# A change to a kernel

A Trainium2 kernel in Tile for eight cores. Each change is traced through the code before it is run; then its result is given, and at the end why.

## The inputs

From the reference program:

~~~python
D_MODEL = 1024
BATCH = 1
SEQ = 128
DEPTH = 1
DEC_BATCH = 1
DEC_SEQ = 512
PAST_LEN = 128
GRID_W = 64
N_DIFF_HEADS = 4
DIFF_HEAD_DIM = 64
ATT_WIDTH = N_DIFF_HEADS * 2 * DIFF_HEAD_DIM
N_FOURIER_GROUPS = 4
FOURIER_GROUP_DIM = 128
FOURIER_WIDTH = N_FOURIER_GROUPS * FOURIER_GROUP_DIM
MIX_WIDTH = ATT_WIDTH + FOURIER_WIDTH
IN_WIDTH = 3 * ATT_WIDTH + FOURIER_WIDTH
ROPE_BASE = 10000.0
Q_BLOCK = 128
N_PEER_HEADS = 8
PEER_KEY_DIM = 256
N_KEYS = 128
N_EXPERTS = N_KEYS * N_KEYS
PEER_TOPK = 16
TOKEN_BLOCK = 128
EPS = 1e-6
kernel_name = "hybrid_diffattn_fnet_peer_dit_step"
_drawn_inputs = setup_float32
def setup_float32(seed: int = 0) -> dict:
    key = jax.random.key(0)
    ks = jax.random.split(key, 24)
    f32 = jnp.float32
    nrm = lambda k, shp, sc: jax.random.normal(k, shp, f32) * sc
    D = D_MODEL
    cshape = (DEC_BATCH, DEPTH, PAST_LEN, N_DIFF_HEADS, 2 * DIFF_HEAD_DIM)
    return {
        "x_prompt": nrm(ks[0], (BATCH, SEQ, D), 1.0),
        "x_sample": nrm(ks[1], (DEC_BATCH, DEC_SEQ, D), 1.0),
        "cache_k": nrm(ks[2], cshape, 1.0),
        "cache_v": nrm(ks[3], cshape, 1.0),
        "c": nrm(ks[4], (DEC_BATCH, D), 1.0),
        "c_ctx": nrm(ks[5], (D,), 1.0),
        "w_mod": nrm(ks[6], (DEPTH, D, 6 * D), D ** -0.5),
        "b_mod": nrm(ks[7], (DEPTH, 6 * D), 0.01),
        "norm1_g": 1.0 + nrm(ks[8], (DEPTH, D), 0.05),
        "w_in": nrm(ks[9], (DEPTH, D, IN_WIDTH), D ** -0.5),
        "lam_q1": nrm(ks[10], (DEPTH, DIFF_HEAD_DIM), 0.1),
        "lam_k1": nrm(ks[11], (DEPTH, DIFF_HEAD_DIM), 0.1),
        "lam_q2": nrm(ks[12], (DEPTH, DIFF_HEAD_DIM), 0.1),
        "lam_k2": nrm(ks[13], (DEPTH, DIFF_HEAD_DIM), 0.1),
        "subln_g": 1.0 + nrm(ks[14], (DEPTH, 2 * DIFF_HEAD_DIM), 0.05),
        "w_fourier": nrm(ks[15], (DEPTH, N_FOURIER_GROUPS, FOURIER_GROUP_DIM, FOURIER_GROUP_DIM), FOURIER_GROUP_DIM ** -0.5),
        "w_out": nrm(ks[16], (DEPTH, MIX_WIDTH, D), MIX_WIDTH ** -0.5),
        "norm2_g": 1.0 + nrm(ks[17], (DEPTH, D), 0.05),
        "w_query": nrm(ks[18], (DEPTH, D, N_PEER_HEADS * PEER_KEY_DIM), D ** -0.5),
        "sub_keys": nrm(ks[19], (DEPTH, N_PEER_HEADS, 2, N_KEYS, PEER_KEY_DIM // 2), (PEER_KEY_DIM // 2) ** -0.5),
        "expert_u": nrm(ks[20], (DEPTH, N_EXPERTS, D), D ** -0.5),
        "expert_v": nrm(ks[21], (DEPTH, N_EXPERTS, D), 0.5),
        "final_g": 1.0 + nrm(ks[22], (D,), 0.05),
    }
def setup_float32(seed=0):
    import zlib
    import numpy as np
    out = dict(_drawn_inputs(seed))
    spreads = {}
    factors = {'lam_q1': 5.712}
    for name, (base, spread) in spreads.items():
        noise = np.random.default_rng([zlib.crc32(name.encode()), seed]).standard_normal(out[name].shape)
        drawn = base * np.exp(spread * noise) if base else spread * noise
        out[name] = __import__('jax').numpy.asarray(drawn.astype(out[name].dtype))
    for name, factor in factors.items():
        out[name] = (out[name] * factor).astype(out[name].dtype)
    return out
def setup_inputs():
    return {k: jnp.asarray(v).astype(jnp.bfloat16) for k, v in setup_float32(0).items()}
~~~

## The kernel

This version passes the check below. Parts that the changes do not touch are left out, as marked.

~~~python
import numpy as np
import concourse.bass as bass
from concourse import mybir
from concourse.kernels.custom_comms.mesh import tile_mesh_einops_device
BF = mybir.dt.bfloat16
F32 = mybir.dt.float32
I32 = mybir.dt.int32
U16 = mybir.dt.uint16
A = mybir.AluOpType
ACT = mybir.ActivationFunctionType
AX = mybir.AxisListType
ALL = [list(range(8))]
EPS = 1e-6
LAM_INIT = 0.2
CORE8 = ("core_a", "core_b", "hbm")
CORE4 = ("core_a", "core_b")
def input_shard_spec():
    return {
        "w_mod": (None, None, CORE8),
        "b_mod": (None, CORE8),
        "cache_k": (None, None, None, CORE4, None),
        "cache_v": (None, None, None, CORE4, None),
        "w_fourier": (None, CORE4, None, None),
        "w_query": (None, None, CORE8),
        "sub_keys": (None, CORE8, None, None, None),
        "expert_u": (None, CORE8, None),
        "expert_v": (None, CORE8, None),
    }
def _bf(a):
    import ml_dtypes
    return np.ascontiguousarray(np.asarray(a, np.float64).astype(np.float32).astype(ml_dtypes.bfloat16))
# ... lines 32 to 60 left out
def kernel(tc, ins, outs):
# ... lines 62 to 68 left out
    d_x1 = [nc.dram_tensor(f"x1_rows{i}", [80, 512], F32) for i in range(2)]
    V, S, G, T, SP = nc.vector, nc.scalar, nc.gpsimd, nc.tensor, nc.sync
    ET = mybir.EngineType
    def act(out, in_, func, **k):
        return S.activation(out, in_, func, **k)
    def gate(dma, after):
        tc.add_manual_dep(dma.ins, after.ins.name, mybir.DependencyInfo(mybir.DependencyClass.Sync, mybir.DependencyReason.DATA), reason="order loads behind an exchange")
    import contextlib
    es = contextlib.ExitStack()
    with es:
# ... lines 79 to 82 left out
        def big(name):
            return psA.tile([128, 2, 512], F32, name=name, tag="big")
        def small(shape, dt, name):
            return psB.tile(shape, dt, name=name, tag="small")
        UT = pers.tile([128, 8, 2048], BF, name="UT", tag="ut")
        big32 = pers.tile([128, 16, 1024], BF, name="big32", tag="wq")
        wq = pers.tile([128, 8, 256], BF, name="wqs")
        cst = pers.tile([128, 512], BF, name="cst")
# ... lines 91 to 94 left out
        skT = pers.tile([128, 2, 128], BF, name="skT")
        modall = pers.tile([128, 48, 2], F32, name="modall")
        vecT = pers.tile([128, 31], F32, name="vecT")
        g2c = pers.tile([64, 3, 256], BF, name="g2c")
        ones4 = pers.tile([64, 64], F32, name="ones4")
        x1 = pers.tile([80, 1024], F32, name="x1")
        nhalf = pers.tile([128, 1], F32, name="nhalf")
        lam = pers.tile([128, 1], F32, name="lam")
        iof = pers.tile([128, 128, 16], BF, name="iof")
        io4 = pers.tile([128, 512], I32, name="io4")
        acA = pers.tile([128, 3, 640], BF, name="acA")
        qTs = pers.tile([128, 2, 640], BF, name="qTs")
        h2 = [pers.tile([128, 4, 80], BF, name=f"h2_{i}") for i in range(2)]
        h2a = [pers.tile([128, 8, 4, 80], BF, name=f"h2a_{i}") for i in range(2)]
        def rstd(out, ss, n, tmp):
            V.tensor_scalar(tmp, ss, 1.0 / n, EPS, op0=A.mult, op1=A.add)
            G.tensor_tensor(out, tmp, nhalf[0:out.shape[0], :], op=A.pow)
        with tc.sbuf_pool(name="front", bufs=1) as fr, tc.sbuf_pool(name="fr2", bufs=2) as fr2:
            f0cm = tc.sbuf_pool(name="f0", bufs=1)
            f0 = f0cm.__enter__()
            cc = f0.tile([128, 2, 8], BF, name="cc")
            wm = f0.tile([128, 8, 768], BF, name="wm")
            wmv = ins["w_mod"][0].rearrange("(p j) c -> p j c", j=8)
            def load_wm(q):
                SP.dma_start(out=wm[:, :, 256 * q:256 * q + 256], in_=wmv[:, :, 256 * q:256 * q + 256])
# ... lines 120 to 130 left out
            warm = f0.tile([128, 1], F32, name="warm")
            act(warm[:], nhalf[:], ACT.Tanh)
            vec = f0.tile([25, 128], BF, name="vec")
            vecb = f0.tile([6, 128], BF, name="vecb")
# ... lines 135 to 139 left out
            lq = fr.tile([1, 4, 64], BF, name="lq")
            for i, n in enumerate(("lam_q1", "lam_k1", "lam_q2", "lam_k2")):
                G.dma_start(out=lq[:, i, :], in_=ins[n][0:1, :])
            one1 = fr.tile([1, 128], F32, name="one1")
            V.memset(one1[:], 1.0)
            xt = f0.tile([128, 5, 1024], BF, name="xt")
# ... lines 146 to 155 left out
            wi = fr.tile([128, 8, 4, 128], BF, name="wi")
# ... lines 157 to 160 left out
            rp = fr.tile([128, 2, 512], BF, name="rp")
# ... lines 162 to 164 left out
            ck = fr.tile([128, 128], BF, name="ck")
            cv = fr.tile([128, 128], BF, name="cv")
            SP.dma_start(out=ck[:], in_=ins["cache_k"][0, 0, :, 0, :])
            SP.dma_start(out=cv[:], in_=ins["cache_v"][0, 0, :, 0, :])
            wf = fr.tile([128, 128], BF, name="wf")
            SP.dma_start(out=wf[:], in_=ins["w_fourier"][0, 0])
            DT = fr.tile([128, 4, 2, 256], BF, name="DT")
            SP.dma_start(out=DT[:, 0:2], in_=d_dft[bass.ds(sh, 1), bass.ds(sh * 256, 256)].rearrange("o (a p) k t -> p (o a) (k t)", p=128))
            SP.dma_start(out=DT[:, 2:4], in_=d_dft[bass.ds(sh, 1), bass.ds(oh * 256, 256)].rearrange("o (a p) k t -> p (o a) (k t)", p=128))
            DP = fr.tile([128, 2, 64], BF, name="DP")
# ... lines 175 to 177 left out
            UN = [big32[:, a, :] for a in range(16)]
            def load_u(a):
                return SP.dma_start(out=big32[:, a:a + 2, :], in_=uv[:, a:a + 2, :])
            load_u(0)
            load_u(2)
            xo = fr.tile([80, 1024], BF, name="xo")
            skn = fr.tile([128, 2, 128], BF, name="skn")
            G.iota(io4[:], pattern=[[0, 4], [1, 128]], base=0, channel_multiplier=0)
            iow = fr.tile([128, 128], I32, name="iow")
            G.iota(iow[:], pattern=[[1, 128]], base=0, channel_multiplier=0)
            th = f0.tile([128, 2, 8], F32, name="th")
            act(th[:], cc[:], ACT.Tanh, scale=0.5)
            V.tensor_scalar(th[:], th[:], 0.5, 0.5, op0=A.mult, op1=A.add)
            sf = f0.tile([128, 2, 8], F32, name="sf")
            V.tensor_tensor(sf[:], th[:], cc[:], op=A.mult)
            sc = f0.tile([128, 8, 4], BF, name="sc")
# ... lines 194 to 196 left out
            xT = fr.tile([128, 8, 768], BF, name="xT")
            ss = fr.tile([128, 5], F32, name="ss")
            rs = fr.tile([128, 5], F32, name="rs")
            rt = fr.tile([128, 5], F32, name="rt")
            cols = {0: (0, 128), 1: (128, 256), 2: (384, 512), 3: (512, 640), 4: (256, 384)}
            order = (0, 1, 4, 2, 3)
            XN = {}
            def norm_a(t):
                junk = f0.tile([128, 1024], BF, name="junk", bufs=2)
                act(junk[:], xt[:, t, :], ACT.Square, accum_out=ss[:, t:t + 1])
            def norm_r(t):
                rstd(rs[:, t:t + 1], ss[:, t:t + 1], 1024, rt[:, t:t + 1])
            def norm_b(t):
                xn = f0.tile([128, 1024], BF, name="xn", bufs=2)
                V.tensor_scalar(xn[:], xt[:, t, :], rs[:, t:t + 1], None, op0=A.mult)
                pt = small([128, 8, 128], BF, "pxt")
                for d in range(8):
                    T.transpose(pt[:, d, :], xn[:, d * 128:(d + 1) * 128], ident)
                XN[t] = pt
            def norm_c(t, eng=None):
                a, b = cols[t]
                (S.copy if eng is S else V.tensor_copy)(xT[:, :, a:b], XN[t][:])
# ... lines 219 to 221 left out
            def warm_pe(n, width=512):
                pwm = big("pwm")
                for _ in range(n):
                    T.matmul(pwm[:, 0, 0:width], ident, cst[:, 0:width], start=True, stop=True)
# ... lines 226 to 232 left out
            modc = f0.tile([128, 12], F32, name="modc")
# ... lines 234 to 242 left out
            A1 = fr.tile([128, 8, 2], F32, name="A1")
            hT = xT
            def modulate(d, lo, hi, c, eng):
                o = hT[:, d, lo:hi]
                if eng is S:
                    act(o, o, ACT.Identity, scale=A1[:, d, c:c + 1], bias=modall[:, d, c:c + 1])
                else:
                    eng.tensor_scalar(o, o, A1[:, d, c:c + 1], modall[:, d, c:c + 1], op0=A.mult, op1=A.add)
            lj = fr.tile([1, 2, 64], F32, name="lj")
            ld = fr.tile([1, 2], F32, name="ld")
# ... lines 253 to 266 left out
            norm_c(1)
            V.tensor_scalar(A1[:], modall[:, 8:16, :], 1.0, None, op0=A.add)
            V.tensor_tensor(A1[:], A1[:], vecT[:, 0:8].unsqueeze(2).broadcast_to([128, 8, 2]), op=A.mult)
            norm_b(2)
# ... lines 271 to 273 left out
            for d in range(8):
                modulate(d, 0, 256, 1, S if d % 2 else V)
                modulate(d, 256, 384, 0, G if d % 2 else (S if d % 4 else V))
            kT = fr.tile([128, 768], BF, name="kT")
            pkA = big("pkA")
            pkB = big("pkB")
            pq = small([128, 320], F32, "pq")
            for d in range(8):
                T.matmul(pkA[:, 0, 0:384], wi[:, d, 1, :], hT[:, d, 0:384], start=(d == 0), stop=(d == 7))
# ... lines 283 to 286 left out
            kraw = fr.tile([128, 2, 256], BF, name="kraw")
            qT = fr.tile([128, 320], BF, name="qT")
            qraw = fr.tile([128, 256], BF, name="qraw")
# ... lines 290 to 293 left out
            modulate(4, 384, 640, 1, G)
            S.copy(kraw[:, 0, :], pkA[:, 0, 0:256])
            modulate(5, 384, 640, 1, V)
            modulate(6, 384, 640, 1, V)
            act(qraw[:], pq[:, 0:256], ACT.Copy, scale=0.125)
            modulate(7, 384, 640, 1, G)
            S.copy(kT[:, 384:512], pkA[:, 0, 256:384])
            V.tensor_scalar(qT[:, 256:320], pq[:, 256:320], 0.125, None, op0=A.mult)
            vfs = fr.tile([128, 5, 256], BF, name="vfs")
            kvp = fr.tile([64, 256], BF, name="kvp")
            wi3 = wi[:].rearrange("p a f c -> p a (f c)")
            PVF = {}
            def vf(t):
                a, b = cols[t]
                lo = 256 if t < 4 else 128
                pvf = small([128, 512], F32, "pvf")
                for d in range(8):
                    T.matmul(pvf[:, lo:512], hT[:, d, a:b], wi3[:, d, lo:512], start=(d == 0), stop=(d == 7))
                PVF[t] = pvf
            def vfc(t):
                S.copy(vfs[:, t, :], PVF[t][:, 256:512])
                if t == 4:
                    S.copy(kvp[:], PVF[t][0:64, 128:384])
            PU = {}
            def utile(a, eng):
                if a not in PU:
                    pu = PU[a] = small([128, 8, 128], BF, "pu")
                    for d in range(8):
                        T.transpose(pu[:, d, :], UN[a][:, d * 128:(d + 1) * 128], ident)
                if eng is None:
                    return
                pu = PU[a]
                return (V.tensor_copy if eng == "v" else G.tensor_copy if eng == "g" else S.copy)(UT[:, :, a * 128:a * 128 + 128], pu[:])
            sb = fr.tile([128, 8, 2, 40], BF, name="sb")
            NQ = {0: 128, 1: 128, 2: 64}
            NK = {0: 640, 1: 640, 2: 128}
            VB = {0: [cv[:]] + [vfs[:, t, 0:128] for t in range(4)], 2: [vfs[:, 4, 0:128]]}
            VB[1] = VB[0]
            MX, EE, ZZ, RR, PS, WT, PO, AN, SO, RO, TM = ({} for _ in range(11))
            for i in range(3):
                MX[i] = fr.tile([128, 2], F32, name=f"mx{i}")
                ZZ[i] = fr.tile([128, 2], F32, name=f"zz{i}")
                RR[i] = fr.tile([128, 2], F32, name=f"rr{i}")
                SO[i] = fr.tile([128, 1], F32, name=f"so{i}")
                RO[i] = fr.tile([128, 1], F32, name=f"ro{i}")
                TM[i] = fr.tile([128, 1], F32, name=f"tm{i}")
            def scores(i, m):
                r = slice(64 * m, 64 * m + 64)
                if i == 2:
                    p = small([128, 128], F32, "psp")
                    T.matmul(p[0:64, :], qT[r, 256:320], kT[r, 384:512], start=True, stop=True)
                    PS[i, m, "v"] = p[0:64, :]
                else:
                    p = big("ps")
                    q = qT[r, i * 128:i * 128 + 128]
                    T.matmul(p[:, 0, 0:320], q, kT[r, 0:320], start=True, stop=True)
                    T.matmul(p[:, 1, 0:64], q, kT[r, 320:384], start=True, stop=True)
                    T.matmul(p[:, 1, 64:320], q, kT[r, 512:768], start=True, stop=True)
                    PS[i, m, "v"] = p[:, :, 0:320]
            def smax(i, m):
                p = PS[i, m, "v"]
                n = NQ[i]
                V.tensor_reduce(MX[i][0:n, m:m + 1], p, axis=AX.XY if len(p.shape) == 3 else AX.X, op=A.max, negate=True)
            def sexp(i, m):
                p = PS[i, m, "v"]
                n = NQ[i]
                e = fr2.tile([128, 640], BF, name=f"e{m}")
                ev = e[0:n, 0:NK[i]]
                if len(p.shape) == 3:
                    ev = ev.rearrange("p (a b) -> p a b", a=2)
                act(ev, p, ACT.Exp, bias=MX[i][0:n, m:m + 1], accum_out=ZZ[i][0:n, m:m + 1])
                EE[i, m] = e
            def sw(i):
                n, k = NQ[i], NK[i]
                V.reciprocal(RR[i][0:n, 1:2], ZZ[i][0:n, 1:2])
                V.tensor_scalar(RR[i][0:n, 0:1], ZZ[i][0:n, 0:1], lam[0:n, :], RR[i][0:n, 1:2], op0=A.mult, op1=A.mult)
                G.tensor_scalar(RR[i][0:n, 1:2], ZZ[i][0:n, 0:1], ZZ[i][0:n, 0:1], EPS, op0=A.mult, op1=A.mult)
                e0, e1 = EE[i, 0][0:n, 0:k], EE[i, 1][0:n, 0:k]
                return V.scalar_tensor_tensor(e1, e1, RR[i][0:n, 0:1], e0, op0=A.mult, op1=A.add)
            def sT(i, eng="s"):
                n, k = NQ[i], NK[i]
                nb = k // 128
                pw = small([128, 5, 128], BF, "pw")
                for b in range(nb):
                    T.transpose(pw[:, b, 0:n], EE[i, 1][0:n, b * 128:(b + 1) * 128], cst[0:n, 0:n])
                wT = fr2.tile([128, 5, 128], BF, name="wT")
                (V.tensor_copy if eng == "v" else S.copy)(wT[:, 0:nb, 0:n], pw[:, 0:nb, 0:n])
                WT[i] = wT
            def spv(i):
                n, nb = NQ[i], NK[i] // 128
                po = small([128, 128], F32, "po")
                for b in range(nb):
                    T.matmul(po[0:n, :], WT[i][:, b, 0:n], VB[i][b], start=(b == 0), stop=(b == nb - 1))
                an = fr2.tile([128, 128], BF, name="an")
                act(an[0:n, :], po[0:n, :], ACT.Square, accum_out=SO[i][0:n, :])
                AN[i] = an
                PO[i] = po
            def snorm_a(i):
                n = NQ[i]
                V.tensor_scalar(TM[i][0:n, :], SO[i][0:n, :], 1.0 / 128, RR[i][0:n, 1:2], op0=A.mult, op1=A.add)
                G.tensor_tensor(RO[i][0:n, :], TM[i][0:n, :], nhalf[0:n, :], op=A.pow)
            def snorm_b(i):
                n = NQ[i]
                V.tensor_scalar(AN[i][0:n, :], PO[i][0:n, :], RO[i][0:n, :], 1.0 - LAM_INIT, op0=A.mult, op1=A.mult)
            def sout(i):
                n = NQ[i]
                pa = small([128, 128], BF, "pa")
                T.transpose(pa[:, 0:n], AN[i][0:n, :], cst[0:n, 0:n])
                o = sb[:, :, 0, 16 * i:16 * i + 16] if i < 2 else sb[:, :, 0, 32:40]
                return V.tensor_scalar(o, pa[:, 0:n].rearrange("p (r i) -> p r i", r=8), vecT[:, 16:17], None, op0=A.mult)
            PR = {}
            def rope_a(raw, tag):
                pr = PR[tag] = small([128, 256], F32, "prr")
                T.matmul(pr[:], rotm, raw, start=True, stop=True)
            def rope(dst, raw, cs, tag):
                if tag not in PR:
                    rope_a(raw, tag)
                pr = PR[tag]
                ta = fr.tile([128, 256], BF, name=f"ta{tag}")
                tb = fr.tile([128, 256], BF, name=f"tb{tag}")
                V.tensor_tensor(ta[:], raw, rp[:, 0, cs], op=A.mult)
                V.tensor_tensor(tb[:], pr[:], rp[:, 1, cs], op=A.mult)
                V.tensor_tensor(dst, ta[:], tb[:], op=A.add)
            f0cm.__exit__(None, None, None)
            f1cm = tc.sbuf_pool(name="f1", bufs=1, reuse_waits="tile")
            f1 = f1cm.__enter__()
            wo = f1.tile([128, 8, 1024], BF, name="wo")
# ... lines 421 to 423 left out
            for s_ in range(2):
                for b in range(2):
                    SP.dma_start(out=xo[32 * s_ + 16 * b:32 * s_ + 16 * b + 16, :], in_=xs[bass.ds(pid * 16 + (256 * s_ + 128 * b), 16), :])
                SP.dma_start(out=xo[64 + 8 * s_:72 + 8 * s_, :], in_=xp[bass.ds(pid * 8 + 64 * s_, 8), :])
            skd = SP.dma_start(out=skn[:], in_=ins["sub_keys"][0, 0].rearrange("p n k -> n p k"))
            SP.dma_start(out=ones4[:], in_=d_ones[:, :])
            SP.dma_start(out=wq[:], in_=ins["w_query"][0].rearrange("(a p) c -> p a c", p=128))
            load_u(4)
            load_u(6)
            cdw = fr.tile([128, 2, 128], BF, name="cdw")
            fc = fr.tile([128, 640], BF, name="fc")
            rope(qT[:, 0:256], qraw[:], slice(0, 256), 0)
            rope(kT[:, 128:384], kraw[:, 0, :], slice(0, 256), 1)
            for d in range(8):
                T.matmul(pkB[:, 1, 0:256], wi[:, d, 1, :], hT[:, d, 384:640], start=(d == 0), stop=(d == 7))
            vf(0)
            S.copy(kraw[:, 1, :], pkB[:, 1, 0:256])
            rope_a(kraw[:, 1, :], 2)
            V.tensor_tensor(lj[:], lqv[:, :, 0, :], lqv[:, :, 1, :], op=A.mult)
            V.tensor_reduce(ld[:], lj[:], axis=AX.X, op=A.add)
            pck = small([128, 128], BF, "pck")
            T.transpose(pck[:], ck[:], ident)
            S.copy(kT[:, 0:128], pck[:])
            act(ld[:], ld[:], ACT.Exp)
            vfc(0)
            scores(2, 0)
            scores(2, 1)
            rope(kT[:, 512:768], kraw[:, 1, :], slice(256, 512), 2)
            smax(2, 0)
            smax(2, 1)
            sexp(2, 0)
            sexp(2, 1)
            scores(0, 0)
            scores(0, 1)
            smax(0, 0)
            V.tensor_scalar(ld[:, 0:1], ld[:, 1:2], ld[:, 0:1], LAM_INIT, op0=A.subtract, op1=A.subtract)
            sexp(0, 0)
            smax(0, 1)
            vf(1)
            pcd = small([128, 256], F32, "pcd")
            T.matmul(pcd[:, 0:128], cdm, wf[:], start=True, stop=True)
            T.matmul(pcd[:, 128:256], nsd, wf[:], start=True, stop=True)
            plam = small([128, 1], F32, "plam")
            T.matmul(plam[:], one1[:], ld[:, 0:1], start=True, stop=True)
            sexp(0, 1)
            S.copy(cdw[:].rearrange("p a b -> p (a b)"), pcd[:])
            V.tensor_copy(lam[:], plam[:])
            sw(2)
            scores(1, 0)
            smax(1, 0)
            sexp(1, 0)
            scores(1, 1)
            smax(1, 1)
            sexp(1, 1)
            sT(2)
            vf(4)
            vfc(1)
            vf(2)
            vfc(4)
            sw(0)
            vf(3)
            vfc(2)
            vfc(3)
            sT(0)
            sw1 = sw(1)
            spv(2)
            sT(1, "v")
            pf = big("pf")
            for t in range(4):
                if t == 2:
                    spv(0)
                T.matmul(pf[:, 0, :], vfs[:, t, 128:256], DT[:, t].rearrange("p a b -> p (a b)"), start=(t == 0), stop=(t == 3))
            T.matmul(pf[:, 1, 0:128], vfs[:, 4, 128:256], DP[:].rearrange("p a b -> p (a b)"), start=True, stop=True)
            snorm_a(2)
            S.copy(fc[:, 0:512], pf[:, 0, :])
            spv(1)
            snorm_a(0)
            snorm_b(2)
            V.tensor_copy(fc[:, 512:640], pf[:, 1, 0:128])
            snorm_a(1)
            snorm_b(0)
            sout(2)
            pfot = big("pfo")
            pfo = pfot[:, 0, 0:320]
            T.matmul(pfo[:, 0:256], cdw[:, 0, :], fc[:, 0:256], start=True, stop=False)
            T.matmul(pfo[:, 0:256], cdw[:, 1, :], fc[:, 256:512], start=False, stop=True)
            T.matmul(pfo[:, 256:320], cdw[:, 0, :], fc[:, 512:576], start=True, stop=False)
            T.matmul(pfo[:, 256:320], cdw[:, 1, :], fc[:, 576:640], start=False, stop=True)
            for b in range(2):
                S.copy(sb[:, :, 1, 16 * b:16 * b + 16], pfo[:, 128 * b:128 * b + 128].rearrange("p (r i) -> p r i", r=8))
            S.copy(sb[:, :, 1, 32:40], pfo[:, 256:320].rearrange("p (r i) -> p r i", r=8))
            sout(0)
            snorm_b(1)
            salast = sout(1)
            for a in range(8, 16, 2):
                q_ = load_u(a)
                if a == 8:
                    gate(q_, salast)
            rv = f1.tile([128, 8, 2, 40], BF, name="rv")
            tile_mesh_einops_device(tc, rv[:].rearrange("p r k t -> p r (k t)"), sb[:].rearrange("p r k t -> p r (k t)"), rearrange="R p S f -> S p R f", replica_groups=ALL)
            g1row = f1.tile([80, 1024], BF, name="g1row")
            gex = f1.tile([128, 8, 80], BF, name="gex")
            gex2 = pers.tile([128, 2, 3, 2, 16, 2], BF, name="gex2")
            A2 = f1.tile([128, 8, 2], F32, name="A2")
            A2e = f1.tile([128, 8, 80], F32, name="A2e")
            B2e = f1.tile([128, 8, 80], F32, name="B2e")
            def expand(dst, src):
                gate(G.tensor_copy(dst[:, :, 0:64], src[:, :, 1:2].broadcast_to([128, 8, 64])), salast)
                gate(G.tensor_copy(dst[:, :, 64:80], src[:, :, 0:1].broadcast_to([128, 8, 16])), salast)
            expand(gex[:], modall[:, 16:24, :])
            gate(G.tensor_scalar(A2[:], modall[:, 32:40, :], 1.0, None, op0=A.add), salast)
            G.tensor_tensor(A2[:], A2[:], vecT[:, 8:16].unsqueeze(2).broadcast_to([128, 8, 2]), op=A.mult)
            expand(A2e[:], A2[:])
            expand(B2e[:], modall[:, 24:32, :])
            for b in range(2):
                for c in range(3):
                    src = modall[:, 40:48, c] if c < 2 else vecT[:, 17:25]
                    gate(G.tensor_copy(gex2[:, b, c], src.rearrange("p (h q b) -> p b h q", h=2, b=2)[:, b].unsqueeze(2).broadcast_to([128, 2, 16, 2])), salast)
            psk = small([128, 2, 128], BF, "psk")
            for i in range(2):
                T.transpose(psk[:, i, :], skn[:, i, :], ident)
            S.copy(skT[:], psk[:])
            utile(0, "s")
            utile(1, "v")
            for hf in range(2):
                pg = small([128, 512], F32, "pg")
                for d in range(4):
                    T.matmul(pg[0:80, d * 128:(d + 1) * 128], gex[:, hf * 4 + d, :], ident, start=True, stop=True)
                S.copy(g1row[:, hf * 512:hf * 512 + 512], pg[0:80, :])
            utile(2, "s")
            utile(3, "s")
            mixT = f1.tile([128, 8, 80], BF, name="mixT")
# ... lines 556 to 561 left out
            ss2 = f1.tile([80, 4], F32, name="ss2")
            rs2 = f1.tile([80, 1], F32, name="rs2")
            tm2 = f1.tile([80, 1], F32, name="tm2")
            jk2 = f1.tile([80, 512], BF, name="jk2")
            for k, (lo, hi) in enumerate(((0, 320), (320, 640), (640, 896), (896, 1024))):
                pot = small([128, 512], F32, "po1")
                po = pot[0:80, 0:hi - lo]
                for kt in range(8):
                    T.matmul(po, mixT[:, kt, :], wo[:, kt, lo:hi], start=(kt == 0), stop=(kt == 7))
                V.tensor_tensor(x1[:, lo:hi], po, g1row[:, lo:hi], op=A.mult)
                (G if k < 2 else V).tensor_tensor(x1[:, lo:hi], x1[:, lo:hi], xo[:, lo:hi], op=A.add)
                act(jk2[:, 0:hi - lo], x1[:, lo:hi], ACT.Square, accum_out=ss2[:, k:k + 1])
            utile(4, "s")
            utile(5, None)
            utile(6, "s")
            utile(7, "s")
            warm_pe(1)
            V.tensor_reduce(tm2[:], ss2[:], axis=AX.X, op=A.add)
            rstd(rs2[:], tm2[:], 1024, tm2[:])
            utile(5, "v")
            xh = [f1.tile([80, 512], BF, name=f"xh{i}") for i in range(2)]
            ph = [small([128, 4, 80], BF, f"ph{i}") for i in range(2)]
            h2f = [f1.tile([128, 4, 80], F32, name=f"h2f{i}") for i in range(2)]
            V.tensor_scalar(xh[0][:], x1[:, 0:512], rs2[:], None, op0=A.mult)
            V.tensor_scalar(xh[1][:], x1[:, 512:1024], rs2[:], None, op0=A.mult)
            for i in range(2):
                for d in range(4):
                    T.transpose(ph[i][:, d, :], xh[i][:, d * 128:(d + 1) * 128], cst[0:80, 0:80])
            V.tensor_tensor(h2f[0][:], ph[0][:], A2e[:, 0:4], op=A.mult)
            V.tensor_tensor(h2[0][:], h2f[0][:], B2e[:, 0:4], op=A.add)
            tile_mesh_einops_device(tc, h2a[0][:].rearrange("p r d t -> p r (d t)"), h2[0][:].rearrange("p d t -> p (d t)"), repeat="R p f -> S p R f", replica_groups=ALL, stream="h0")
            V.tensor_tensor(h2f[1][:], ph[1][:], A2e[:, 4:8], op=A.mult)
            h2last = V.tensor_tensor(h2[1][:], h2f[1][:], B2e[:, 4:8], op=A.add)
            tile_mesh_einops_device(tc, h2a[1][:].rearrange("p r d t -> p r (d t)"), h2[1][:].rearrange("p d t -> p (d t)"), repeat="R p f -> S p R f", replica_groups=ALL, stream="h1")
            kva = f1.tile([64, 8, 256], BF, name="kva")
            gate(G.tensor_copy(iof[:], iow[:].unsqueeze(2).broadcast_to([128, 128, 16])), h2last)
            kvl = f1.tile([64, 256], BF, name="kvl")
            V.tensor_copy(kvl[:], kvp[:])
            tile_mesh_einops_device(tc, kva[:], kvl[:], repeat="R p f -> S p R f", replica_groups=ALL)
            for a in range(8, 15):
                utile(a, "v" if a in (9, 11, 13) else "s")
            for i in range(2):
                for s in range(2):
                    SP.dma_start(out=outs[2 + i][0, 0, s * 64:s * 64 + 64, :, :], in_=kva[:].rearrange("p (h s) f -> p h s f", s=2)[:, :, s, i * 128:(i + 1) * 128])
            for hf in range(2):
                SP.dma_start(out=d_x1[hf][:, :], in_=x1[:, 512 * hf:512 * hf + 512])
            f1cm.__exit__(None, None, None)
        with tc.sbuf_pool(name="pe0", bufs=1, reuse_waits="tile") as p0:
# ... lines 610 to 614 left out
            s_sb = pe.tile([128, 10, 128], F32, name="s_sb")
            v16 = pe.tile([128, 10, 16], F32, name="v16")
            def top2(dst, src, wrk, low, lists):
                for k in lists:
                    V.max(dst[:, k, 0:8], src[:, k, :])
                for k in lists:
                    V.match_replace(wrk[:, k, :], dst[:, k, 0:8], src[:, k, :], low)
                for k in lists:
                    V.max(dst[:, k, 8:16], wrk[:, k, :])
            AC = {}
            def acs(e):
                return acA[:, e, :] if e < 3 else AC[0][:, 640 * (e - 3):640 * (e - 2)]
            def u_mm(pu2, e, i):
                for hf in range(2):
                    for d in range(4):
                        T.matmul(pu2[:, hf, 0:320], UT[:, 4 * i + d, e * 128:(e + 1) * 128], h2a[i][:, hf * 4:hf * 4 + 4, d, :], start=(i == 0 and d == 0), stop=(i == 1 and d == 3))
            def u_act(pu2, e):
                act(acs(e).rearrange("p (a b) -> p a b", a=2), pu2[:, :, 0:320], ACT.Gelu)
            def u_step(e):
                pu2 = big("pu2")
                for i in range(2):
                    u_mm(pu2, e, i)
                u_act(pu2, e)
            pq2 = [big(f"pq2_{c}") for c in range(2)]
            for i in range(2):
                for c in range(2):
                    for hf in range(2):
                        for d in range(4):
                            T.matmul(pq2[c][:, hf, 0:320], wq[:, 4 * i + d, c * 128:(c + 1) * 128], h2a[i][:, hf * 4:hf * 4 + 4, d, :], start=(i == 0 and d == 0), stop=(i == 1 and d == 3))
            for c in range(2):
                S.copy(qTs[:, c, :].rearrange("p (a b) -> p a b", a=2), pq2[c][:, :, 0:320])
            VV = p0.tile([128, 16, 1024], BF, name="VV")
# ... lines 647 to 649 left out
            for g in range(3):
                nt = 2 if g < 2 else 1
                pss = small([128, 512], F32, "pss")
                for i in range(nt):
                    for c in range(2):
                        T.matmul(pss[:, i * 256 + c * 128:i * 256 + c * 128 + 128], qTs[:, c, 128 * (2 * g + i):128 * (2 * g + i) + 128], skT[:, c, :], start=True, stop=True)
                w = 256 * nt
                V.scalar_tensor_tensor(s_sb[:, g * 4:g * 4 + 2 * nt, :].rearrange("p a b -> p (a b)").bitcast(I32), pss[:, 0:w].bitcast(I32), -128, io4[:, 0:w], op0=A.bitwise_and, op1=A.bitwise_or)
# ... lines 658 to 661 left out
            AC[0] = pers.tile([128, 13 * 640], BF, name="ac", tag="wq")
            pg2 = big("pg2")
            for b in range(2):
                for c in range(3):
                    T.matmul(pg2[0:64, b, c * 128:(c + 1) * 128], gex2[:, b, c].rearrange("p h a q -> p (h a q)"), ident, start=True, stop=True)
            S.copy(g2c[:].rearrange("p c (b k) -> p b c k", b=2), pg2[0:64, :, 0:384].rearrange("p b (c k) -> p b c k", c=3))
            u_step(3)
            ii = pe.tile([128, 160], I32, name="ii")
            V.tensor_scalar(ii[:], v16[:].rearrange("p a b -> p (a b)").bitcast(I32), 127, None, op0=A.bitwise_and)
            fi = pe.tile([128, 5, 2, 16], F32, name="fi")
# ... lines 672 to 674 left out
            cand = pe.tile([128, 5, 54], F32, name="cand")
            code = pe.tile([128, 5, 54], F32, name="code")
# ... lines 677 to 682 left out
            t16 = pe.tile([128, 5, 16], F32, name="t16")
            cw = pe.tile([128, 5, 54], F32, name="cw")
            for h in range(0, 5, 5):
                top2(t16, cand, cw, -3.0e38, range(h, h + 5))
            mk = pe.tile([128, 5, 54], F32, name="mk")
# ... lines 688 to 691 left out
            zz = pe.tile([128, 5], F32, name="zz")
            V.tensor_reduce(zz[:], cand[:], axis=AX.X, op=A.add)
            V.reciprocal(zz[:], zz[:])
            key = pe.tile([128, 5, 54, 2], U16, name="key")
# ... lines 696 to 698 left out
            k16 = pe.tile([128, 5, 16], F32, name="k16")
# ... lines 700 to 702 left out
            ex = pe.tile([128, 2, 80], I32, name="ex")
            V.tensor_scalar(ex[:, 0, :], kk.bitcast(I32), 23, None, op0=A.logical_shift_right)
            V.tensor_scalar(ex[:, 1, :], kk.bitcast(I32), 16, 127, op0=A.logical_shift_right, op1=A.bitwise_and)
            exb = pe.tile([128, 5, 3, 16], BF, name="exb")
# ... lines 707 to 714 left out
            el = pers.tile([48, 640], BF, name="el")
            V.tensor_copy(el[:], pe3[0:48, :])
            eT = pers.tile([128, 3, 80], BF, name="eT")
            tile_mesh_einops_device(tc, eT[:], el[:].rearrange("q (s t) -> q s t", s=8), rearrange="R (c p) S f -> S (R p) c f", sizes={"c": 3}, replica_groups=ALL)
            pg2_ = pe2
            gr = {}
            CH = [4, 0, 1, 2, 3]
            XY = []
            def xy(j, part=2):
                sl = slice(16 * CH[j], 16 * CH[j] + 16)
                bc = lambda i: eT[:, i, sl].unsqueeze(1).broadcast_to([128, 128, 16])
                if part != 1:
                    X = pg2_.tile([128, 128, 16], BF, name="X")
                    V.tensor_tensor(X[:], bc(0), iof[:], op=A.is_equal)
                    V.tensor_tensor(X[:], X[:], bc(2), op=A.mult)
                    XY.append([X])
                if part != 0:
                    Y = pg2_.tile([128, 128, 16], BF, name="Y")
                    V.tensor_tensor(Y[:], bc(1), iof[:], op=A.is_equal)
                    XY[j].append(Y)
            def gmm(j):
                X, Y = XY[j]
                gs = pg2_.tile([128, 8, 16, 16], BF, name="gs")
                for q in range(4):
                    pgt = small([128, 4, 128], F32, "pgt")
                    for i in range(4):
                        T.matmul(pgt[:, i, :], Y[:, :, 4 * q + i], X[:, :, 4 * q + i], start=True, stop=True)
                    S.copy(gs[:].rearrange("p s i t -> p (s i) t")[:, :, 4 * q:4 * q + 4], pgt[:].rearrange("p t i -> p i t"))
                g_ = p0.tile([128, 8, 16, 16], BF, name=f"gr{j}")
                tile_mesh_einops_device(tc, g_[:].rearrange("p r i t -> p r (i t)"), gs[:].rearrange("p s i t -> p s (i t)"), rearrange="R p S f -> S p R f", replica_groups=ALL)
                gr[CH[j]] = g_
            xy(0)
# ... lines 747 to 766 left out
            x1c = pers.tile([64, 5, 256], F32, name="x1c", tag="ut")
            for hf in range(2):
                SP.dma_start(out=x1c[32 * hf:32 * hf + 32], in_=d_x1[hf][:, :].rearrange("(j p) (q c) -> (p q) j c", j=5, q=2))
            acv = lambda t: t.rearrange("p e (r t) -> p e r t", r=8)
            aTs, reds, s3s, yas = {}, {}, {}, {}
            epst = pe2.tile([64, 1], F32, name="epst")
            V.memset(epst[:], EPS)
            def mk_aT(j):
                aT = pe2.tile([128, 16, 8, 16], BF, name="aT")
                g_ = gr[j][:].rearrange("p r i t -> p i r t")
                V.tensor_tensor(aT[:, 0:3], acv(acA[:])[:, :, :, 16 * j:16 * j + 16], g_[:, 0:3], op=A.mult)
                for lo, hi in ((3, 14), (14, 16)) if j == CH[0] else ((3, 16),):
                    V.tensor_tensor(aT[:, lo:hi], acv(AC[0][:, 0:8320].rearrange("p (e t) -> p e t", t=640))[:, lo - 3:hi - 3, :, 16 * j:16 * j + 16], g_[:, lo:hi], op=A.mult)
                aTs[j] = aT
            def fin_a(j):
                x2 = x1c[:, j, :]
                tmp = pe2.tile([64, 256], F32, name="tmp")
                last = V.tensor_tensor(tmp[:], reds[j][:], g2c[:, 1 if j < 4 else 0, :], op=A.mult)
                V.tensor_tensor(x2, tmp[:], x2, op=A.add)
                s3 = pe2.tile([64, 1], F32, name="s3")
                jk = pe2.tile([64, 256], BF, name="jk")
                act(jk[:], x2, ACT.Square, accum_out=s3[:])
                s3s[j] = s3
                return last
            def fin_b(j):
                x2 = x1c[:, j, :]
                r3 = pe2.tile([64, 1], F32, name="r3")
                ps3 = big("ps3")
                T.matmul(ps3[0:64, 0, 0:1], ones4[:], s3s[j][:], start=True, stop=True)
                act(r3[:], ps3[0:64, 0, 0:1], ACT.Sqrt, bias=epst[:])
                V.reciprocal(r3[:], r3[:])
                yb = pe2.tile([64, 256], BF, name="yb")
                V.scalar_tensor_tensor(yb[:], x2, r3[:], g2c[:, 2, :], op0=A.mult, op1=A.mult)
                ya = pe2.tile([128, 1024], BF, name="ya")
                for hf in range(2):
                    cs = slice(512 * hf, 512 * hf + 512)
                    if j < 4:
                        tile_mesh_einops_device(tc, ya[:, cs], yb[32 * hf:32 * hf + 32, :], repeat="R (p q) c -> S (R p) (q c)", sizes={"q": 2}, replica_groups=ALL, stream=f"ag{hf}")
                    else:
                        for s_ in range(2):
                            r0 = 32 * hf + 16 * s_
                            tile_mesh_einops_device(tc, ya[64 * s_:64 * s_ + 64, cs], yb[r0:r0 + 16, :], repeat="R (p q) c -> S (R p) (q c)", sizes={"q": 2}, replica_groups=ALL, stream=f"ag{hf}")
                yas[j] = ya
            def fin_c(j, after=None):
                o = SP.dma_start(out=outs[1][0, 128 * j:128 * j + 128, :] if j < 4 else outs[0][0], in_=yas[j][:])
                if after is not None:
                    gate(o, after)
            mk_aT(CH[0])
            mk_aT(CH[1])
            for n, j in enumerate(CH):
                part = pe2.tile([128, 1024], BF, name="part")
                red = pe2.tile([64, 256], BF, name="red")
                reds[j] = red
                for k, (lo, hi) in enumerate(((0, 512), (512, 1024)) if n < 4 else ((0, 512), (512, 768), (768, 1024))):
                    pvv = small([128, 512], F32, "pvv")
                    for e in range(16):
                        T.matmul(pvv[:, 0:hi - lo], aTs[j][:, e].rearrange("p r t -> p (r t)"), VV[:, e, lo:hi], start=(e == 0), stop=(e == 15))
                        if n and k == 1 and e == 9:
                            fin_b(CH[n - 1])
                            if n < 4:
                                fin_c(CH[n - 1])
                    if k == 0 and n:
                        fin_a(CH[n - 1])
                    S.copy(part[:, lo:hi], pvv[:, 0:hi - lo])
                    if hi % 512 == 0:
                        hf = hi // 512 - 1
                        tile_mesh_einops_device(tc, red[32 * hf:32 * hf + 32, :], part[:, 512 * hf:512 * hf + 512], reduce="R (S p) (q c) -> S (p q) c", sizes={"q": 2}, op=A.add, replica_groups=ALL, stream="rs")
                if n + 2 < 5:
                    mk_aT(CH[n + 2])
            last = fin_a(CH[4])
            fin_c(CH[3], last)
# ... lines 838 to 842 left out
~~~

## The check

Each version is built for the chip and then run in the instruction-level simulator with its race detector on. The run must end, and the outputs must be finite and agree with the reference within bounds. A version can fail by a data race, a semaphore race, a deadlock, NaN or inf, wrong values, a read of memory that it has not written, or a refusal by the build. The simulator fills memory that was never written with NaN and refuses most reads of bytes that still belong to an earlier tile. Tile gives a tile its slot at its first write; tiles of one tag take their slots in the order in which the code first writes them, while other ready work may be reordered; a deadlock over slots is found when the kernel is built.

## Change 1, to the kernel above

~~~diff
--- before.py
+++ after.py
@@ -340,9 +340,11 @@
             def scores(i, m):
                 r = slice(64 * m, 64 * m + 64)
                 if i == 2:
-                    p = small([128, 128], F32, "psp")
-                    T.matmul(p[0:64, :], qT[r, 256:320], kT[r, 384:512], start=True, stop=True)
-                    PS[i, m, "v"] = p[0:64, :]
+                    if m == 0:
+                        PS[i, "t"] = small([128, 2, 128], F32, "psp")
+                    p = PS[i, "t"]
+                    T.matmul(p[0:64, m, :], qT[r, 256:320], kT[r, 384:512], start=True, stop=True)
+                    PS[i, m, "v"] = p[0:64, m, :]
                 else:
                     p = big("ps")
                     q = qT[r, i * 128:i * 128 + 128]
@@ -353,6 +355,9 @@
             def smax(i, m):
                 p = PS[i, m, "v"]
                 n = NQ[i]
+                if i == 2:
+                    V.tensor_reduce(MX[i][0:n, :], PS[i, "t"][0:64], axis=AX.X, op=A.max, negate=True)
+                    return
                 V.tensor_reduce(MX[i][0:n, m:m + 1], p, axis=AX.XY if len(p.shape) == 3 else AX.X, op=A.max, negate=True)
             def sexp(i, m):
                 p = PS[i, m, "v"]
@@ -430,14 +435,18 @@
             SP.dma_start(out=wq[:], in_=ins["w_query"][0].rearrange("(a p) c -> p a c", p=128))
             load_u(4)
             load_u(6)
+            vf(0)
             cdw = fr.tile([128, 2, 128], BF, name="cdw")
             fc = fr.tile([128, 640], BF, name="fc")
+            rope_a(qraw[:], 0)
+            rope_a(kraw[:, 0, :], 1)
             rope(qT[:, 0:256], qraw[:], slice(0, 256), 0)
             rope(kT[:, 128:384], kraw[:, 0, :], slice(0, 256), 1)
             for d in range(8):
                 T.matmul(pkB[:, 1, 0:256], wi[:, d, 1, :], hT[:, d, 384:640], start=(d == 0), stop=(d == 7))
-            vf(0)
+            vfc(0)
             S.copy(kraw[:, 1, :], pkB[:, 1, 0:256])
+            vf(1)
             rope_a(kraw[:, 1, :], 2)
             V.tensor_tensor(lj[:], lqv[:, :, 0, :], lqv[:, :, 1, :], op=A.mult)
             V.tensor_reduce(ld[:], lj[:], axis=AX.X, op=A.add)
@@ -445,12 +454,11 @@
             T.transpose(pck[:], ck[:], ident)
             S.copy(kT[:, 0:128], pck[:])
             act(ld[:], ld[:], ACT.Exp)
-            vfc(0)
+            vfc(1)
             scores(2, 0)
             scores(2, 1)
             rope(kT[:, 512:768], kraw[:, 1, :], slice(256, 512), 2)
             smax(2, 0)
-            smax(2, 1)
             sexp(2, 0)
             sexp(2, 1)
             scores(0, 0)
@@ -459,7 +467,7 @@
             V.tensor_scalar(ld[:, 0:1], ld[:, 1:2], ld[:, 0:1], LAM_INIT, op0=A.subtract, op1=A.subtract)
             sexp(0, 0)
             smax(0, 1)
-            vf(1)
+            vf(4)
             pcd = small([128, 256], F32, "pcd")
             T.matmul(pcd[:, 0:128], cdm, wf[:], start=True, stop=True)
             T.matmul(pcd[:, 128:256], nsd, wf[:], start=True, stop=True)
@@ -468,41 +476,38 @@
             sexp(0, 1)
             S.copy(cdw[:].rearrange("p a b -> p (a b)"), pcd[:])
             V.tensor_copy(lam[:], plam[:])
-            sw(2)
             scores(1, 0)
             smax(1, 0)
             sexp(1, 0)
+            vfc(4)
             scores(1, 1)
             smax(1, 1)
             sexp(1, 1)
-            sT(2)
-            vf(4)
-            vfc(1)
             vf(2)
-            vfc(4)
-            sw(0)
             vf(3)
             vfc(2)
-            vfc(3)
+            sw(0)
             sT(0)
             sw1 = sw(1)
-            spv(2)
-            sT(1, "v")
+            vfc(3)
+            sT(1)
+            sw(2)
+            sT(2, "v")
             pf = big("pf")
             for t in range(4):
-                if t == 2:
+                if t == 1:
                     spv(0)
+                if t == 3:
+                    spv(1)
                 T.matmul(pf[:, 0, :], vfs[:, t, 128:256], DT[:, t].rearrange("p a b -> p (a b)"), start=(t == 0), stop=(t == 3))
             T.matmul(pf[:, 1, 0:128], vfs[:, 4, 128:256], DP[:].rearrange("p a b -> p (a b)"), start=True, stop=True)
-            snorm_a(2)
             S.copy(fc[:, 0:512], pf[:, 0, :])
-            spv(1)
             snorm_a(0)
-            snorm_b(2)
             V.tensor_copy(fc[:, 512:640], pf[:, 1, 0:128])
+            spv(2)
             snorm_a(1)
             snorm_b(0)
-            sout(2)
+            snorm_a(2)
             pfot = big("pfo")
             pfo = pfot[:, 0, 0:320]
             T.matmul(pfo[:, 0:256], cdw[:, 0, :], fc[:, 0:256], start=True, stop=False)
@@ -514,7 +519,9 @@
             S.copy(sb[:, :, 1, 32:40], pfo[:, 256:320].rearrange("p (r i) -> p r i", r=8))
             sout(0)
             snorm_b(1)
-            salast = sout(1)
+            sout(1)
+            snorm_b(2)
+            salast = sout(2)
             for a in range(8, 16, 2):
                 q_ = load_u(a)
                 if a == 8:
@@ -569,7 +576,7 @@
                 for kt in range(8):
                     T.matmul(po, mixT[:, kt, :], wo[:, kt, lo:hi], start=(kt == 0), stop=(kt == 7))
                 V.tensor_tensor(x1[:, lo:hi], po, g1row[:, lo:hi], op=A.mult)
-                (G if k < 2 else V).tensor_tensor(x1[:, lo:hi], x1[:, lo:hi], xo[:, lo:hi], op=A.add)
+                (G if k < 3 else V).tensor_tensor(x1[:, lo:hi], x1[:, lo:hi], xo[:, lo:hi], op=A.add)
                 act(jk2[:, 0:hi - lo], x1[:, lo:hi], ACT.Square, accum_out=ss2[:, k:k + 1])
             utile(4, "s")
             utile(5, None)
@@ -808,9 +815,11 @@
                             tile_mesh_einops_device(tc, ya[64 * s_:64 * s_ + 64, cs], yb[r0:r0 + 16, :], repeat="R (p q) c -> S (R p) (q c)", sizes={"q": 2}, replica_groups=ALL, stream=f"ag{hf}")
                 yas[j] = ya
             def fin_c(j, after=None):
-                o = SP.dma_start(out=outs[1][0, 128 * j:128 * j + 128, :] if j < 4 else outs[0][0], in_=yas[j][:])
-                if after is not None:
-                    gate(o, after)
+                for hf in range(2):
+                    cs = slice(512 * hf, 512 * hf + 512)
+                    o = SP.dma_start(out=outs[1][0, 128 * j:128 * j + 128, cs] if j < 4 else outs[0][0][:, cs], in_=yas[j][:, cs])
+                    if after is not None:
+                        gate(o, after)
             mk_aT(CH[0])
             mk_aT(CH[1])
             for n, j in enumerate(CH):
@@ -828,7 +837,10 @@
                     if k == 0 and n:
                         fin_a(CH[n - 1])
                     S.copy(part[:, lo:hi], pvv[:, 0:hi - lo])
-                    if hi % 512 == 0:
+                    if hi - lo == 256:
+                        q0 = lo // 256 - 2
+                        tile_mesh_einops_device(tc, red[32 + q0:64:2, :], part[:, lo:hi], reduce="R (S p) c -> S p c", op=A.add, replica_groups=ALL, stream=f"rs{q0}")
+                    elif hi % 512 == 0:
                         hf = hi // 512 - 1
                         tile_mesh_einops_device(tc, red[32 * hf:32 * hf + 32, :], part[:, 512 * hf:512 * hf + 512], reduce="R (S p) (q c) -> S (p q) c", sizes={"q": 2}, op=A.add, replica_groups=ALL, stream="rs")
                 if n + 2 < 5:
~~~

### Trace

1. The diff in order.
 - `scores`: for i == 2 both maps share one `psp` tile [128, 2, 128] F32 (1024 bytes, one bank, tag `small`).
 - `smax`: for i == 2 one reduce writes both columns of `MX[2]`; the second call is removed.
 - Front order: `vf(0)` and two `rope_a` move ahead of the ropes; `vfc(0)`, `vf(1)`, `vfc(1)`, `vf(4)`, `vfc(4)` and `vfc(3)` move (tag `small`, buffer `vfs`).
 - `sw(2)` and `sT(2)` move behind `sw(1)` and `sT(1)`; the copy engines of `sT` change (tags `e0`, `e1`, `wT`, `small`).
 - `spv`, `snorm_*` and `sout` are reordered; `salast` becomes `sout(2)`.
 - `x1` add: G for k < 3.
 - `fin_c`: two half-width output DMAs.
 - Last chunk: reduce per 256 columns into `red[32 + q0:64:2]`, streams `rs0` and `rs1`.

2. The shared `psp`. `T.matmul(p[0:64, m, :], qT[r, 256:320], kT[r, 384:512], start=True, stop=True)` has r = 0:64 for m = 0 and r = 64:128 for m = 1. Columns 0..127 and 128..255 of one bank are written, each by a single matmul, so the cleared has_written bits of the first do no harm: nothing accumulates later. Is anything else ordered between them? The operands lie in different row tiles (K = 64 at start partitions 0 and 64), and both outputs go to partitions 0..63 of one bank. The Trainium skill's PSUM page says that different row tiles may not access one bank at the same time, and that two such writes of one tiling mode into one bank × quadrant raise a collision. The two calls are adjacent, and both are on TensorE, where queue order alone does not keep row tiles apart. Before the change each map had its own tile and hence its own bank. This stays open as a possible bank conflict.

3. The combined reduce. `V.tensor_reduce(MX[i][0:n, :], PS[i, "t"][0:64], axis=AX.X, ...)` takes [64, 2, 128] to [64, 2], with n = 64. `smax(2, 0)` stands after both `scores(2, *)`, so both halves are written before it. `sexp(2, 1)` reads column 1, which this reduce wrote. One PSUM input is legal on VectorE. Closed.

4. The early ropes. `rope_a(qraw[:], 0)` and `rope_a(kraw[:, 0, :], 1)` set `PR[0]` and `PR[1]`; `rope` then finds the tag and writes no second tile. `qraw` and `kraw[:, 0]` were written before by `act(qraw...)` and `S.copy(kraw[:, 0, :], ...)`. `vf(0)` reads `hT` columns 0..127, modulated earlier. Closed.

5. The `vfs` copies. `PVF[0]` is written before `vfc(0)`, and likewise 1, 4, 2 and 3. All five precede the `pf` loop, and `spv(2)` reads `vfs[:, 4]`, filled by `vfc(4)`. No stale name remains. Closed.

6. Slots of `e0` and `e1`. `fr2` has `bufs=2`, and `e = fr2.tile([128, 640], BF, name=f"e{m}")` is created in the order (2, m), (0, m), (1, m). With two slots per tag, `EE[1, m]` takes its slot when `EE[2, m]` is released, so every access of `EE[2, m]` must be over. Which accesses are these in the new text?
 - `EE[2, 0]`: `sexp(2, 0)`, then `sw(2)`.
 - `EE[2, 1]`: `sexp(2, 1)`, `sw(2)` in place, then `T.transpose(pw[:, b, 0:n], EE[i, 1][0:n, ...])` in `sT(2)`.

 So the first write of `EE[1, 1]`, the Exp in `sexp(1, 1)`, needs the transposes of `sT(2)` finished. In the text they now stand later; that alone is no fault. In the old text `sT(2)` also stood after `sexp(1, 1)`, and its transposes went ahead of that Exp.

7. Can `sT(2)` be moved ahead now? Its transposes are the first write of a `pw` tile of tag `small`. Tiles of a tag are first written in code order. The order of `small` in the old text was: pw of 2, ..., pw of 0, po of 2, pw of 1. The new order is: psp, pvf(4), pcd, plam, pvf(2), pvf(3), pw(0), pw(1), pw(2), po(0), po(1), po(2). So pw(2) cannot be written until pw(1) has been. Free banks do not help, since the constraint is one of order; the slot count of `psB` (its line is left out) does not enter.

8. What does pw(1) need? `sT(1)` transposes `EE[1, 1]`, which `sw(1)` updates in place and `sexp(1, 1)` fills first. The chain is:
 - the Exp of `sexp(1, 1)` waits for the slot of `EE[2, 1]`;
 - that release waits for the transposes of `sT(2)`;
 - these wait for their `pw` slot, behind the first write of pw(1);
 - that write is the transposes of `sT(1)`, which read `EE[1, 1]`, not yet written.

 The chain closes on itself. Does `sw(2)` offer an exit? Its inputs `lam`, `ZZ[2]` and both `EE[2]` tiles depend on nothing of block 1. `EE[2, 1]` still has the transposes as an accessor and is not released.

9. Does the naming of the tag open an exit? If the default tag were the variable name `e`, all six tiles would share two slots: (2,0), (2,1), (0,0), (0,1), (1,0), (1,1). Then (0,1) would wait for (2,1), hence for pw(2), behind pw(0), which reads (0,1). The circle only comes sooner. In the old order pw(2) was first and read only block 2. The circle holds either way.

10. `wT`, two slots: pw(2)'s copy needs `spv(0)` to have read `wT` of 0. `spv(0)` depends on po(0), after pw(2)'s transposes but not after its copy; with pvf(3) released by `vfc(3)` it can go, unless the hidden `psB` count is very small. No second circle is shown here.

11. The rest. The added k = 2 `x1` add is on SBUF operands only, so G is legal. `fin_c` writes each column half once, reading `yas[j]`. In the last reduce, `part` is [128, 256]: 8 × 16 rows to 16 rows of `red` at 32 + q0, step 2; the old `(p q)` row was 32 + 2p + q, so q = q0 gives the same rows, 32..63 covered once each. `salast = sout(2)` only moves the gates.

12. Weighing: the slot circle of steps 6 to 9 rests on printed lines, is met on every schedule and shows while the kernel is built, before anything runs. The row-tile conflict of step 2 could only appear in a run. The forecast is that the build finds a deadlock over the slots of `e1` and `small`.

Verdict before the run: it deadlocks (chance of passing: 4 in 100).

### Result

The version failed with a data race.

~~~text
concourse.bass_interp.WorkerRaceCondition: Worker process crashed during simulation: 1 (exit code 1), 2 (exit code 1), 3 (exit code 1), 4 (exit code 1), 5 (exit code 1), 6 (exit code 1), 7 (exit code 1), 8 (exit code 1)
Worker 1 raised bass_rust.PsumBankConflict: PSUM bank conflict (core 0): PE WRITE(psp_526) and the earlier PE WRITE(psp_526) both use PSUM bank 6, partitions 0-31, and nothing orders them: the earlier instruction is PE instruction #304 and engine PE is only synchronized with PE instructions through #282. PSUM collision: two Tensor Engine matmuls from different row tiles (stationary operands at SBUF partitions 0 and 64, tiling mode 64x64) write the same PSUM bank quadrant (partitions 0-63 and 0-63) without ordering. The PE array runs different row tiles of one tiling mode concurrently; on trn2  [cut]
Prior Instruction I-527 :  PE Matmult wait:S[DVE_88]>=43 out=[dt.float32@psp_526_set:[[256, 64], [1, 128]]] in=[dt.bfloat16@kT_395_set+384:[[768, 64], [1, 128]], dt.bfloat16@qT_418_set+256:[[320, 64], [1, 64]]] start_tensor_calc=True stop_tensor_calc=True tile_size=(64, 64) tile_position=(0, 0) ldweights=False  layer=timed_kernel
Current Instruction I-528 :  PE Matmult out=[dt.float32@psp_526_set+128:[[256, 64], [1, 128]]] in=[dt.bfloat16@kT_395_set+49536:[[768, 64], [1, 128]], dt.bfloat16@qT_418_set+20736:[[320, 64], [1, 64]]] start_tensor_calc=True stop_tensor_calc=True tile_size=(64, 64) tile_position=(64, 0) ldweights=False  update:S[PE_88]+=2 layer=timed_kernel
Prior Instruction Traceback:
File "kernel.py", line 458, in kernel
scores(2, 0)
File "kernel.py", line 346, in scores
T.matmul(p[0:64, m, :], qT[r, 256:320], kT[r, 384:512], start=True, stop=True)
~~~

## Trying a fix

Step 2 found this: I-527 and I-528 are the m = 0 and m = 1 matmuls of `scores(2, m)`, row tiles 0 and 64, both writing `psp_526` in bank 6. Each map needs its own bank; the two-bank `big` tile supplies that and keeps the joint reduce.

~~~diff
--- before.py
+++ after.py
@@ -342,8 +342,8 @@
                 if i == 2:
                     if m == 0:
-                        PS[i, "t"] = small([128, 2, 128], F32, "psp")
+                        PS[i, "t"] = big("psp")
                     p = PS[i, "t"]
-                    T.matmul(p[0:64, m, :], qT[r, 256:320], kT[r, 384:512], start=True, stop=True)
-                    PS[i, m, "v"] = p[0:64, m, :]
+                    T.matmul(p[0:64, m, 0:128], qT[r, 256:320], kT[r, 384:512], start=True, stop=True)
+                    PS[i, m, "v"] = p[0:64, m, 0:128]
                 else:
                     p = big("ps")
@@ -357,5 +357,5 @@
                 n = NQ[i]
                 if i == 2:
-                    V.tensor_reduce(MX[i][0:n, :], PS[i, "t"][0:64], axis=AX.X, op=A.max, negate=True)
+                    V.tensor_reduce(MX[i][0:n, :], PS[i, "t"][0:64, :, 0:128], axis=AX.X, op=A.max, negate=True)
                     return
                 V.tensor_reduce(MX[i][0:n, m:m + 1], p, axis=AX.XY if len(p.shape) == 3 else AX.X, op=A.max, negate=True)
~~~

Map 1 now starts 2048 bytes after map 0, in the next bank, and the reduce reads only the 128 written columns of each. Tag `big` gains one tile between `pkB` and the first `ps`; its readers, the reduce and two Exps, need no later `big` tile, and no bank is added. What remains is a fault in the unrun part, such as the split last reduce with its stepped rows and new streams, or the reordered slots. Chance of passing: 77 in 100.

The patched version passed the check.

The run confirms that separate banks cure the conflict while `smax(2, 0)` still reduces both maps in one instruction; the patched version was not run on a chip. The patch adds no wait between the two matmuls. It gives up the compact one-bank `psp`: the tile now holds a whole two-bank `big` slot until the Exp of `sexp(2, 1)` has read it. The three edits depend on one another and were run together.

## Why change 1 failed

The deciding rule is in the Trainium skill's PSUM page: two TensorE writes from different row tiles of one tiling mode into one bank × quadrant collide unless software orders them, and disjoint columns do not help. The original kernel was protected by a tile per map, since PSUM tiles are padded to a bank and two live tiles never share one. The rule is the chip's too: the page measured error 1004 at four or more fp32 columns per matmul, and here there are 128 (this pair on a chip: not run).

The trace in hindsight. Step 2 reached the cause but left it "open as a possible bank conflict", although it had already stated that the calls are adjacent, that both are on TensorE and that queue order does not keep row tiles apart. With no wait between the two matmuls, that was enough to close it as the failure.

Steps 6, 8 and 9 went wrong, with "The chain closes on itself", and step 12 ranked that circle first as "met on every schedule". The failing version was built and reached simulation, and the patched version passed with the order `sT(0)`, `sT(1)`, `sT(2)` unchanged, so the circle does not exist as claimed. The false premise is step 6's "takes its slot when `EE[2, m]` is released": slots come from a free pool, so the third tile of a tag may take the slot of either earlier one. `EE[0, 1]` is released after the transposes of `sT(0)`; these need no Exp of block 1, and pw(0) stands before pw(1). So the Exp of `sexp(1, 1)` can take that slot without waiting for `sT(2)`, and step 7's order of pw(1) before pw(2) does no harm.

Step 9's single tag `e` would close a circle, but "The circle holds either way" is false, because with tags `e0` and `e1` there is none, and both builds agree with that reading.

To carry over. When two matmuls are merged into one PSUM tile, compare the start partitions of their operands: different row tiles of one tiling mode writing one bank × quadrant need a real order or separate banks or quadrants, even on disjoint columns and in adjacent queue positions.
